# A change to a kernel

A Trainium2 kernel in Tile for eight cores. Each change is traced through the code before it is run; then its result is given, and at the end why.

## The inputs

From the reference program:

~~~python
D_MODEL = 1024
BATCH = 1
SEQ = 1024
DEPTH = 1
N_MIXERS = 2
N_LAYERS_A = (DEPTH + N_MIXERS - 1) // N_MIXERS
N_LAYERS_B = DEPTH // N_MIXERS
N_META = 16
D_RNN = D_MODEL
N_LRU_BLOCKS = 4
LRU_BLOCK = D_RNN // N_LRU_BLOCKS
CONV_WIDTH = 4
LRU_C = 8.0
HEAD_DIM = 64
N_Q_HEADS = D_MODEL // HEAD_DIM
N_KV_HEADS = 4
Q_PER_KV = N_Q_HEADS // N_KV_HEADS
WINDOW = 128
QKV_WIDTH = (N_Q_HEADS + 2 * N_KV_HEADS) * HEAD_DIM
N_BUCKETS = 32
MAX_EXACT = N_BUCKETS // 2
MAX_DISTANCE = WINDOW
N_EXPERTS = 64
TOP_K = 8
N_GROUPS = 8
TOPK_GROUPS = 4
D_EXPERT = 256
D_SHARED = 256
ROUTED_SCALE = 2.5
EXPERT_BLOCK = 256
ALPHA = (2 * DEPTH) ** 0.25
BETA = (8 * DEPTH) ** -0.25
LN_EPS = 1e-5
kernel_name = "hybrid_rglru_swa_sink_moe_deepnorm"
_drawn_inputs = setup_float32
def setup_float32(seed: int = 0) -> dict:
    key = jax.random.key(0)
    ks = jax.random.split(key, 24)
    f32 = jnp.float32
    nrm = lambda k, s, sc: jax.random.normal(k, s, f32) * sc
    u = jax.random.uniform(ks[8], (N_LAYERS_A, D_RNN), f32, minval=0.9, maxval=0.999)
    s8 = u ** (1.0 / LRU_C)
    a_param = jnp.log(s8) - jnp.log1p(-s8)
    return {
        "x": nrm(ks[0], (BATCH, SEQ, D_MODEL), 1.0),
        "meta_tokens": nrm(ks[1], (N_META, D_MODEL), 1.0),
        "rg_w_in": nrm(ks[2], (N_LAYERS_A, D_MODEL, 2 * D_RNN), D_MODEL ** -0.5),
        "rg_b_in": nrm(ks[3], (N_LAYERS_A, 2 * D_RNN), 0.01),
        "rg_conv_w": nrm(ks[4], (N_LAYERS_A, CONV_WIDTH, D_RNN), CONV_WIDTH ** -0.5),
        "rg_conv_b": nrm(ks[5], (N_LAYERS_A, D_RNN), 0.01),
        "rg_w_gates": nrm(ks[6], (N_LAYERS_A, N_LRU_BLOCKS, LRU_BLOCK, 2 * LRU_BLOCK), LRU_BLOCK ** -0.5),
        "rg_b_gates": nrm(ks[7], (N_LAYERS_A, N_LRU_BLOCKS, 2 * LRU_BLOCK), 0.01),
        "rg_a_param": a_param,
        "rg_w_out": nrm(ks[9], (N_LAYERS_A, D_RNN, D_MODEL), D_RNN ** -0.5 * BETA),
        "attn_w_qkv": nrm(ks[10], (N_LAYERS_B, D_MODEL, QKV_WIDTH), D_MODEL ** -0.5),
        "attn_sinks": nrm(ks[11], (N_LAYERS_B, N_Q_HEADS), 1.0),
        "attn_w_o": nrm(ks[12], (N_LAYERS_B, N_Q_HEADS * HEAD_DIM, D_MODEL), (N_Q_HEADS * HEAD_DIM) ** -0.5 * BETA),
        "rel_bias_table": nrm(ks[13], (N_BUCKETS, N_Q_HEADS), 0.5),
        "ln_gain": 1.0 + nrm(ks[14], (DEPTH, 2, D_MODEL), 0.02),
        "ln_bias": nrm(ks[15], (DEPTH, 2, D_MODEL), 0.02),
        "router_w": nrm(ks[16], (DEPTH, D_MODEL, N_EXPERTS), D_MODEL ** -0.5),
        "router_bias": nrm(ks[17], (DEPTH, N_EXPERTS), 0.01),
        "expert_w_gu": nrm(ks[18], (DEPTH, N_EXPERTS, D_MODEL, 2 * D_EXPERT), D_MODEL ** -0.5),
        "expert_w_down": nrm(ks[19], (DEPTH, N_EXPERTS, D_EXPERT, D_MODEL), D_EXPERT ** -0.5 * BETA),
        "shared_w_gu": nrm(ks[20], (DEPTH, D_MODEL, 2 * D_SHARED), D_MODEL ** -0.5),
        "shared_w_down": nrm(ks[21], (DEPTH, D_SHARED, D_MODEL), D_SHARED ** -0.5 * BETA),
    }
def setup_float32(seed=0):
    import zlib
    import numpy as np
    out = dict(_drawn_inputs(seed))
    spreads = {}
    factors = {'rg_b_gates': 16.76}
    for name, (base, spread) in spreads.items():
        noise = np.random.default_rng([zlib.crc32(name.encode()), seed]).standard_normal(out[name].shape)
        drawn = base * np.exp(spread * noise) if base else spread * noise
        out[name] = __import__('jax').numpy.asarray(drawn.astype(out[name].dtype))
    for name, factor in factors.items():
        out[name] = (out[name] * factor).astype(out[name].dtype)
    return out
def setup_inputs():
    return {k: jnp.asarray(v).astype(jnp.bfloat16) for k, v in setup_float32(0).items()}
~~~

## The kernel

This version passes the check below. Parts that the changes do not touch are left out, as marked.

~~~python
import concourse.bass as bass
from concourse.ap import dram_disjoint_views
from concourse import mybir
from concourse.libnrt import PhysicalAddress, get_dma_mask_from_physical, logical_to_physical_core_id
F16 = mybir.dt.float16
F32 = mybir.dt.float32
BF = mybir.dt.bfloat16
I32 = mybir.dt.int32
AF = mybir.ActivationFunctionType
OP = mybir.AluOpType
AX = mybir.AxisListType
P = 128
D = 1024
KD = 8
NC = 8
# ... lines 16 to 20 left out
EL = 8
# ... lines 22 to 33 left out
GROUPS = [list(range(8))]
# ... lines 35 to 44 left out
def kernel(tc, ins, outs):
# ... lines 46 to 52 left out
    class Ordered:
# ... lines 54 to 57 left out
        def __getattr__(self, op):
            f = getattr(self.eng, op)
            def call(*a_, **k_):
                i_ = f(*a_, **k_)
# ... lines 62 to 68 left out
    PE, DV, AC, GP = Ordered(nc.tensor), Ordered(nc.vector), Ordered(nc.scalar), Ordered(nc.gpsimd)
    def bulk_dma(o, i, window=4, gate=None):
        ins_ = nc.sync.dma_start(out=o, in_=i)
        if gate is not None:
            tc.add_manual_dep(ins_.ins, gate.ins.name, SYNC, reason="bulk gate")
        bulk.append(ins_)
        if len(bulk) > window:
            tc.add_manual_dep(ins_.ins, bulk[-1 - window].ins.name, SYNC, reason="bulk window")
        return ins_
    with (
        tc.tile_pool(name="const", bufs=1) as cp,
        tc.tile_pool(name="wts", bufs=1) as wp,
        tc.tile_pool(name="dram", bufs=1, space=bass.MemoryType.DRAM) as dr,
        tc.tile_pool(name="ps", bufs=1, space=bass.MemoryType.PSUM) as pp,
    ):
        def bank(shape, tag, dt=F32):
            return pp.tile(shape, dt, name="bank_" + tag, tag=tag, bufs=BANKS[tag])
        zero = cp.tile([P, D], BF, name="zero")
# ... lines 87 to 93 left out
        nc.vector.tensor_scalar(out=iota1[:], in0=iota_i[:], scalar1=1.0, scalar2=None, op0=OP.add)
# ... lines 95 to 98 left out
        ident = cp.tile([P, P], BF, name="ident")
        nc.vector.tensor_scalar(out=ident[:], in0=iota[:, 0:P], scalar1=pidx[:, 0:1], scalar2=None, op0=OP.is_equal)
# ... lines 101 to 103 left out
        h1all = dr.tile([1024, D], BF, name="h1all")
        acc = dr.tile([1024, D], BF, name="acc")
        hown = cp.tile([P, D], BF, name="hown")
        h1b = cp.tile([P, D], BF, name="h1b")
        lnp1 = cp.tile([P, 2, D], BF, name="lnp1")
        rb = cp.tile([P, 64], BF, name="rb")
        rw = cp.tile([P, KD, 64], BF, name="rw")
        wout = wp.tile([P, KD, D], BF, name="wout", tag="wo")
        gu_all = wp.tile([P, EL, KD, 512], BF, name="gu_all")
        dn_all = wp.tile([P, EL, 2, D], BF, name="dn_all")
        PAY = 2 * P + 4
        zsa = wp.tile([P, NC, 2 * P], BF, name="zsa", tag="sdn")
        zra = wp.tile([P, NC, 2 * P], BF, name="zra", tag="ln2")
        zrb = wp.tile([P, NC, PAY], BF, name="zrb", tag="sgu")
        lb = cp.tile([33, D], BF, name="lb")
        lq = cp.tile([4, 2, 256], BF, name="lq")
        sel4 = cp.tile([4, P], BF, name="sel4")
        perm = cp.tile([P, P], BF, name="perm")
        pavg = cp.tile([P, P], F32, name="pavg")
        exp4 = cp.tile([32, P], BF, name="exp4")
        gq = cp.tile([P, 2, 256], F32, name="gq")
        epst = cp.tile([P, 1], F32, name="epst")
        nc.gpsimd.memset(epst[:], EPS)
# ... lines 127 to 129 left out
        nc.gpsimd.tensor_scalar(out=identA[:], in0=ident[:], scalar1=AHI, scalar2=None, op0=OP.mult)
        identB = cp.tile([P, P], BF, name="identB")
        nc.gpsimd.tensor_scalar(out=identB[:], in0=ident[:], scalar1=ALO, scalar2=None, op0=OP.mult)
        GS = cp.tile([P, 2, 64], F32, name="GS")
        rbh = cp.tile([P, 64], F32, name="rbh")
        G = cp.tile([P, KD, 64], F32, name="G")
# ... lines 136 to 143 left out
        with pa_pool as pa:
            x = ins["x"][0]
            xs = gu_all[:, 6].rearrange("p k f -> p (k f)").rearrange("p (t d) -> p t d", d=D)
            zsb = pa.tile([P, NC, PAY], BF, name="zsb")
            xm = pa.tile([2 * PRE, D], BF, name="xm")
            win = gu_all[:, 7]
# ... lines 150 to 152 left out
            pid = nc.sync.partition_id()
# ... lines 154 to 162 left out
            for t in range(2):
                nc.scalar.dma_start(out=prowb[2 * t:2 * t + 2, :], in_=rows2(bin2[1 - t, bass.ds(pida // 2 * 256, 256)]))
            pidv = nc.vector.partition_id()
            pidp = nc.gpsimd.partition_id()
            blk = pid // 2
            half = pid % 2
            wv = ins["rg_w_in"][0].rearrange("(k p) f -> p k f", p=P)
            for i in range(3):
                bulk_dma(xs[:, i, :], x[bass.ds(half * HALF + i * P, P), :], **big)
            for q in range(2):
                bulk_dma(win[:, 4 * q:4 * q + 4, 0:2 * P], wv[:, 4 * q:4 * q + 4, bass.ds(blk * 256 + 1024, 256)], **big)
            bulk_dma(rw[:], ins["router_w"][0].rearrange("(k p) e -> p k e", p=P), **big)
            bulk_dma(xs[:, 3, :], x[bass.ds(half * HALF + 3 * P, P), :], **big)
            bulk_dma(wg[:], ins["rg_w_gates"][0, 0].rearrange("(k p) f -> p k f", p=P), **big)
            bulk_dma(win[:, :, 2 * P:], wv[:, :, bass.ds(blk * 256, 256)], **big)
            nc.scalar.dma_start(out=prow2[0:8, :], in_=rows2(ins["ln_gain"][0, 0]))
            nc.scalar.dma_start(out=prow2[8:16, :], in_=rows2(ins["ln_bias"][0, 0]))
            pre = [AC.preload_act_table_set("natural_log_exp_and_others")]
            bulk_dma(hown[:], x[bass.ds(half * HALF + pid // 2 * P, P), :], **big)
            wov = ins["rg_w_out"][0].rearrange("(k p) f -> p k f", p=P)
            for q in range(8):
                bulk_dma(wout[:, q, :], wov[:, q, :])
# ... lines 185 to 190 left out
            def load_expert(e, gate=None):
                g_ = gu_all[:, e]
                gv = ins["expert_w_gu"][0, e].rearrange("(k p) f -> p k f", p=P)
                for q in range(4):
                    bulk_dma(g_[:, 2 * q:2 * q + 2], gv[:, 2 * q:2 * q + 2], gate=gate)
                dv = ins["expert_w_down"][0, e].rearrange("(k p) f -> p k f", p=P)
                for q in range(2):
                    bulk_dma(dn_all[:, e, q], dv[:, q], gate=gate)
            load_expert(0)
            load_expert(1)
            hT = pa.tile([P, KD, L], BF, name="hT")
# ... lines 202 to 212 left out
            pwm = bank([P, 512], "a")
            def warm(n):
                for _ in range(n):
                    PE.matmul(pwm[:], zero[:, 0:P], zero[:, 0:512], start=True, stop=True)
# ... lines 217 to 219 left out
            DV.tensor_copy(half1[:, 0:1], flag[:, bass.ds(pidv % 2, 1)])
            DV.tensor_scalar(out=half1[:, 1:2], in0=half1[:, 0:1], scalar1=-1.0, scalar2=1.0, op0=OP.mult, op1=OP.add)
# ... lines 222 to 224 left out
            pt = bank([P, KD, 2, PRE], "t", BF)
            for k in range(KD):
                PE.transpose(pt[:, k].rearrange("p a b -> p (a b)"), xm[:, k * P:(k + 1) * P], ident[0:2 * PRE, 0:2 * PRE])
            DV.tensor_copy(hT[:, :, 0:PRE].unsqueeze(2), pt[:, :, bass.ds(pidv % 2, 1), :])
            pst = bank([P, 36], "m", BF)
            def load_tile(i):
                pt = bank([P, KD, P], "t", BF)
                for k in range(KD):
                    PE.transpose(pt[:, k, :], xs[:, i, k * P:(k + 1) * P], ident[:])
# ... lines 234 to 241 left out
            def params_b():
                PE.transpose(pst[:, 16:20], prowb[:], ident[0:4, 0:4])
                DV.tensor_copy(prm[:, 16:20], pst[:, 16:20])
            def params_a():
                PE.transpose(pst[:, 0:16], prow[:], ident[0:16, 0:16])
                DV.tensor_copy(prm[:, 0:16], pst[:, 0:16])
                AC.activation(sp[:, 0:2], ap_, AF.Abs)
                AC.activation(sp[:, 2:4], sp[:, 0:2], AF.Exp, scale=-1.0)
                AC.activation(sp[:, 4:6], sp[:, 2:4], AF.Ln, bias=1.0)
                AC.preload_act_table_set("exp_and_others")
                for j in range(2):
                    for k in range(4):
                        DV.tensor_scalar(out=diag[:, j, k, :], in0=ident[:], scalar1=prm[:, CW + 4 * j + k:CW + 1 + 4 * j + k], scalar2=None, op0=OP.mult)
            def params_c():
                DV.tensor_scalar(out=sp[:, 6:8], in0=ap_, scalar1=-1.0, scalar2=0.0, op0=OP.mult, op1=OP.max)
                DV.tensor_tensor(out=sp[:, 8:10], in0=sp[:, 4:6], in1=sp[:, 6:8], op=OP.add)
# ... lines 258 to 261 left out
            def xr_mm(c, j, pu):
                c0, c1 = chunks[c]
                for k in range(KD):
                    PE.matmul(pu, win[:, k, j * P:(j + 1) * P], hT[:, k, c0:c1], start=k == 0, stop=k == KD - 1)
            def xr_out(c, j, pu):
                c0, c1 = chunks[c]
                DV.tensor_scalar(out=xr[:, j, 3 + c0:3 + c1], in0=pu, scalar1=prm[:, BI + j:BI + 1 + j], scalar2=None, op0=OP.add)
            def conv(c, j):
                c0, c1 = chunks[c]
                pu = bank([P, c1 - c0], "y")
                for k in range(4):
                    PE.matmul(pu[:], diag[:, j, k, :], xr[:, j, c0 + k:c1 + k], start=k == 0, stop=k == 3)
                if c == 0 and j == 0:
                    AC.activation(xc[:, j, c0:c1], pu[:], AF.Identity, bias=prm[:, CB + j:CB + 1 + j])
                else:
                    DV.tensor_scalar(out=xc[:, j, c0:c1], in0=pu[:], scalar1=prm[:, CB + j:CB + 1 + j], scalar2=None, op0=OP.add)
            def gate_mm(c, j, t):
                cs = slice(*chunks[c])
                pg = bank([P, cs.stop - cs.start], "t")
                for kk in range(2):
                    PE.matmul(pg[:], wg[:, kk, t * 256 + j * P:t * 256 + (j + 1) * P], xc[:, kk, cs], start=kk == 0, stop=kk == 1)
                dst = a if t == 1 else bx
                AC.activation(dst[:, j, cs], pg[:], AF.Tanh, scale=0.5, bias=sp[:, 12 + 2 * t + j:13 + 2 * t + j])
                if t == 1:
                    AC.activation(a[:, j, cs], a[:, j, cs], AF.Exp, scale=sp[:, 10 + j:11 + j], bias=sp[:, 10 + j:11 + j])
# ... lines 287 to 294 left out
            def root(c, js):
                cs = slice(*chunks[c])
                AC.activation(a2[:, js, cs], a2[:, js, cs], AF.Sqrt, scale=-0.25, bias=sp[:, 16:17])
            def gate_fix(c, j):
                cs = slice(*chunks[c])
                DV.scalar_tensor_tensor(out=bx[:, j, cs], in0=bx[:, j, cs], scalar=1.0, in1=xc[:, j, cs], op0=OP.add, op1=OP.mult)
                if c == 0:
                    DV.tensor_scalar(out=bx[:, j, 0:PRE], in0=bx[:, j, 0:PRE], scalar1=half1[:, 1:2], scalar2=None, op0=OP.mult)
            def cum(c, j):
                cs = slice(*chunks[c])
                if c == 0:
                    DV.tensor_tensor_scan(out=ca[:, j, cs], data0=a[:, j, cs], data1=e1[:], initial=0.0, op0=OP.mult, op1=OP.add)
# ... lines 307 to 309 left out
            def y_mm(n):
                for _ in range(n):
# ... lines 312 to 315 left out
                    if k == 0:
                        py_[j] = bank([P, HALF], "g")
                    ymm.append(PE.matmul(py_[j][:], win[:, k, (2 + j) * P:(3 + j) * P], hT[:, k, PRE:], start=k == 0, stop=k == KD - 1))
# ... lines 319 to 321 left out
            pus = [bank([P, CH], "g")[:] for _ in range(2)]
# ... lines 323 to 338 left out
            PE.transpose(pst[:, 20:36], prow2[:], ident[0:16, 0:16])
            for j in range(2):
                pu = bank([P, L - CH], "g")[:]
# ... lines 342 to 361 left out
            Wb = pa.tile([P, KD, 64], F32, name="Wb")
# ... lines 363 to 370 left out
            for j in range(2):
                AC.activation(y[:, j, :], py_[j][:], AF.Gelu_apprx_tanh, bias=prm[:, BI + 2 + j:BI + 3 + j])
            ccm = tc.collective(replica_groups=GROUPS, shared_outs=[zra[:], zrb[:]], sems=2)
            cc = ccm.__enter__()
            def payload(q0, q1, j, zt_, src, E=DV, pv=pidv):
                zq = zt_[:].rearrange("p (q h) f -> p q h f", h=2)
                return E.tensor_tensor(out=zq[:, q0:q1, bass.ds(pv % 2, 1), j * P:(j + 1) * P].rearrange("p q h t -> p q (h t)"), in0=y[:, j, q0 * P:q1 * P].rearrange("p (q t) -> p q t", t=P), in1=src[:, j, PRE + q0 * P:PRE + q1 * P].rearrange("p (q t) -> p q t", t=P), op=OP.mult)
# ... lines 378 to 380 left out
            def hscan(c, j):
                cs = slice(*chunks[c])
                DV.tensor_tensor_scan(out=hs[:, j, cs], data0=a[:, j, cs], data1=bx[:, j, cs], initial=0.0 if c == 0 else hs[:, j, CH - 1:CH], op0=OP.mult, op1=OP.add)
# ... lines 384 to 395 left out
            na = cc.remote_dma_broadcast_einops(zra[:], zsa[:], remote_sem=cc.sems[0], rearrange="R p S t -> S p R t")
            DV.tensor_copy(zsf[:, :, P:], hs[:, :, L - 1].unsqueeze(1).to_broadcast([P, NC, 2]))
            plast = payload(0, 4, 1, zsb, hs)
            nb = cc.remote_dma_broadcast_einops(zrb[:].bitcast(F32), zsf, remote_sem=cc.sems[1], rearrange="R p S t -> S p R t")
            for k in range(KD):
                DV.tensor_scalar(out=G[:, k, :], in0=rw[:, k, :], scalar1=prm[:, 20 + k:21 + k], scalar2=None, op0=OP.mult)
            GP.tensor_tensor(out=Wb[:], in0=rw[:], in1=prm[:, 28:36].unsqueeze(2).to_broadcast([P, KD, 64]), op=OP.mult)
            DV.reduce_sum(GS[:, 0, :], G[:].rearrange("p k e -> p e k"), axis=AX.X)
            DV.reduce_sum(GS[:, 1, :], Wb[:].rearrange("p k e -> p e k"), axis=AX.X)
            GP.tensor_scalar(out=rbh[:], in0=rb[:], scalar1=0.5, scalar2=None, op0=OP.add)
            po = [bank([P, 512], "g") for _ in range(2)]
            GP.tensor_copy(sel4[:].rearrange("p (t c) -> p t c", c=4), ident[0:4, 0:4].unsqueeze(1).to_broadcast([4, 32, 4]))
            GP.tensor_copy(exp4[:].rearrange("p (t c) -> p t c", c=4), ident[0:32, 0:32].unsqueeze(2).to_broadcast([32, 32, 4]))
            GP.tensor_copy(perm[:].rearrange("p (t c) -> p t c", c=4), ident[:].rearrange("p (c t) -> p t c", c=4))
            def resid(q):
                for i_, idm in enumerate((identA, identB)):
                    PE.matmul(po[q][:], idm[:], hown[:, q * 512:(q + 1) * 512], start=i_ == 0, stop=False)
            def ln_bcast():
                for i_ in range(2):
                    for q in range(2):
                        h_ = slice(32 * i_, 32 * i_ + 1)
                        pb_ = bank([P, 512], "t")
                        PE.matmul(pb_[:], onesb[h_, :], lb[h_, q * 512:(q + 1) * 512], start=True, stop=True)
                        AC.copy(lnp1[:, i_, q * 512:(q + 1) * 512], pb_[:])
            ln_bcast()
            pS = bank([P, 2, 64], "m")
# ... lines 422 to 424 left out
            PE.matmul(pS[:].rearrange("p a e -> p (a e)"), onesf[:], GS[:].rearrange("p a e -> p (a e)"), start=True, stop=True)
            cc.wait_inc(cc.sems[0], na, acquire=[zra[:]])
            cc.wait_inc(cc.sems[1], nb, acquire=[zrb[:]])
            ccm.__exit__(None, None, None)
            hin = cp.tile([P, 4, 2], F32, name="hin")
            hini = DV.tensor_scalar(out=hin[:], in0=zrb[:].bitcast(F32).rearrange("p (b h) f -> p b h f", h=2)[:, :, 0, P:], scalar1=half1[:, 0:1], scalar2=None, op0=OP.mult)
            zT = cp.tile([P, KD, P], BF, name="zT")
            za4 = zra[:].rearrange("p (b h) f -> p b h f", h=2)
            zb4 = zrb[:].rearrange("p (b h) f -> p b h f", h=2)
            for k in range(KD):
                b_, j = k // 2, k % 2
                yca = za4[:, b_, bass.ds(pidv % 2, 1), j * P:(j + 1) * P].rearrange("p h f -> p (h f)")
                yhl = zb4[:, b_, bass.ds(pidv % 2, 1), j * P:(j + 1) * P].rearrange("p h f -> p (h f)")
                DV.scalar_tensor_tensor(out=zT[:, k, :], in0=yca, scalar=hin[:, b_, j:j + 1], in1=yhl, op0=OP.mult, op1=OP.add)
            def proj(q, ks):
                for k in ks:
                    PE.matmul(po[q][:], zT[:, k, :], wout[:, k, q * 512:(q + 1) * 512], start=False, stop=k == KD - 1)
            proj(0, range(KD))
            proj(1, range(4))
            for n in range(2):
                bulk_dma(accv[:, n, :], zero[:], gate=plast)
            load_expert(2, hini)
            for n in range(2, 5):
                bulk_dma(accv[:, n, :], zero[:], gate=hini)
        with tc.tile_pool(name="pm", bufs=1) as pm, tc.tile_pool(name="pw", bufs=2) as pw:
            identf = pm.tile([P, P], F32, name="identf")
            GP.tensor_copy(identf[:], ident[:])
# ... lines 452 to 467 left out
            DV.tensor_scalar(out=tid[:], in0=iota_i[:, 0:NC], scalar1=128.0, scalar2=-NOIDX, op0=OP.mult, op1=OP.add)
            DV.tensor_scalar(out=tid[:], in0=tid[:], scalar1=pidx[:, 0:1], scalar2=None, op0=OP.add)
            DV.tensor_copy(B[:, :, :, 0], tid[:].unsqueeze(2).to_broadcast([P, NC, EL]))
            zt = pm.tile([P, D], F32, name="zt", tag="zt")
            zTf = pm.tile([P, KD, P], F32, name="zTf", tag="zTf")
            st = pm.tile([P, 2, 6], F32, name="st0")
            lnw = wp.tile([P, D], F32, name="lnw", tag="wo")
            Wr = pm.tile([P, NC, EL], F32, name="Wr")
            h1views = dram_disjoint_views(h1all[:], 2)
            h1v = [v.rearrange("(r p) d -> p r d", p=P) for v in h1views]
            ptf = [None, None]
            pl = bank([P, 64], "a")
            def z_copy(q):
                sl = slice(q * 512, (q + 1) * 512)
                AC.copy(zt[:, sl], po[q][:])
                DV.bn_stats(st[:, q, :], po[q][:])
            def z_tr(q):
                ptf[q] = bank([P, 4, P], "t")
                for k in range(4):
                    PE.transpose(ptf[q][:, k, :], zt[:, (4 * q + k) * P:(4 * q + k + 1) * P], identf[:])
                AC.copy(zTf[:, 4 * q:4 * q + 4, :], ptf[q][:])
            def logits(q):
                for k in range(4 * q, 4 * q + 4):
                    PE.matmul(pl[:], zTf[:, k, :], G[:, k, :], start=k == 0, stop=k == KD - 1)
# ... lines 492 to 494 left out
            proj(1, range(7, KD))
            z_copy(1)
            AC.copy(SC[:], pS[:])
# ... lines 498 to 501 left out
            DV.bn_aggr(mv[:, 0:2], st[:].rearrange("p a b -> p (a b)"))
            DV.tensor_scalar(out=mv[:, 3:4], in0=mv[:, 1:2], scalar1=EPS, scalar2=None, op0=OP.add)
            GP.tensor_tensor(out=mv[:, 2:3], in0=mv[:, 3:4], in1=mhalf[:], op=OP.pow)
            DV.tensor_scalar(out=mv[:, 4:5], in0=mv[:, 0:1], scalar1=-1.0, scalar2=None, op0=OP.mult)
            ccm = tc.collective(replica_groups=GROUPS, shared_outs=[*h1views, Wr[:]], sems=3)
            cc = ccm.__enter__()
            nh = []
            sl = [slice(0, 512), slice(512, D), slice(512, 768), slice(768, D)]
            def ln_a(q):
                DV.scalar_tensor_tensor(out=lnw[:, sl[q]], in0=zt[:, sl[q]], scalar=mv[:, 0:1], in1=lnp1[:, 0, sl[q]], op0=OP.subtract, op1=OP.mult)
            def ln_b(q):
                DV.scalar_tensor_tensor(out=h1b[:, sl[q]], in0=lnw[:, sl[q]], scalar=mv[:, 2:3], in1=lnp1[:, 1, sl[q]], op0=OP.mult, op1=OP.add)
            def send_h1(q):
                nh.append(cc.remote_dma_broadcast_einops(h1v[q][:, :, sl[q]], h1b[:, sl[q]], remote_sem=cc.sems[q], repeat="R p d -> S p R d"))
# ... lines 516 to 520 left out
            lgi = DV.scalar_tensor_tensor(out=lg[:, 0, :], in0=SC[:, 0, :], scalar=mv[:, 4:5], in1=pl[:], op0=OP.mult, op1=OP.add)
            DV.scalar_tensor_tensor(out=lg[:, 1, :], in0=lg[:, 0, :], scalar=mv[:, 2:3], in1=SC[:, 1, :], op0=OP.mult, op1=OP.add)
            sc = pm.tile([P, 64], F32, name="sc")
            AC.activation(sc[:], lg[:, 1, :], AF.Tanh, scale=0.5)
            ln_b(2)
            ch = pm.tile([P, 8, 8], F32, name="ch")
            chf = ch[:].rearrange("p g e -> p (g e)")
            DV.scalar_tensor_tensor(out=chf, in0=sc[:], scalar=0.5, in1=rbh[:], op0=OP.mult, op1=OP.add)
            g8 = pm.tile([P, 8, 8], F32, name="g8")
            for g in range(8):
                DV.max(g8[:, g, :], ch[:, g, :])
            DV.tensor_scalar(out=sc[:], in0=sc[:], scalar1=0.5, scalar2=0.5, op0=OP.mult, op1=OP.add)
            gs = pm.tile([P, 8], F32, name="gs")
            DV.tensor_tensor(out=gs[:], in0=g8[:, :, 0], in1=g8[:, :, 1], op=OP.add)
            t8 = pm.tile([P, 8], F32, name="t8")
            DV.max(t8[:], gs[:])
            gm = pm.tile([P, 8], F32, name="gm")
            DV.tensor_scalar(out=gm[:], in0=gs[:], scalar1=t8[:, 3:4], scalar2=-1e30, op0=OP.is_lt, op1=OP.mult)
            cm = pm.tile([P, 8, 8], F32, name="cm")
            DV.tensor_tensor(out=cm[:], in0=ch[:], in1=gm[:].unsqueeze(2).to_broadcast([P, 8, 8]), op=OP.add)
            cmf = cm[:].rearrange("p g e -> p (g e)")
            e8 = pm.tile([P, 8], F32, name="e8")
            DV.max(e8[:], cmf)
            ws = pm.tile([P, 64], F32, name="ws")
            wsum = pm.tile([P, 2], F32, name="wsum")
            DV.scalar_tensor_tensor(out=ws[:], in0=cmf, scalar=e8[:, 7:8], in1=sc[:], op0=OP.is_ge, op1=OP.mult, accum_out=wsum[:, 0:1])
            DV.tensor_scalar(out=wsum[:, 1:2], in0=wsum[:, 0:1], scalar1=1e-20, scalar2=None, op0=OP.add)
            DV.reciprocal(wsum[:, 1:2], wsum[:, 1:2])
            W = pm.tile([P, 64], F32, name="W")
            wlast = DV.tensor_scalar(out=W[:], in0=ws[:], scalar1=wsum[:, 1:2], scalar2=2.5, op0=OP.mult, op1=OP.mult)
            ln_b(3)
            pgq = bank([P, 512], "t")
            PE.matmul(pgq[:], sel4[:], lq[:].rearrange("p a d -> p (a d)"), start=True, stop=True)
# ... lines 554 to 560 stand in the diff
            for n in range(5, 8):
                bulk_dma(accv[:, n, :], zero[:], gate=lgi if n < 6 else wlast)
            send_h1(1)
            cc.wait_inc(cc.sems[0], nh[0], acquire=[h1views[0]])
# ... lines 565 to 571 stand in the diff
                for k in range(KD):
                    PE.transpose(pth[:, k, :], h1b[:, k * P:(k + 1) * P], ident[:])
                AC.copy(h1T[:], pth[:])
            ssl = pm.tile([P, FE], F32, name="ssl")
            psg_ = []
            def shared_2(ks):
                if not psg_:
                    psg_.append(bank([P, 512], "t"))
                for k in ks:
                    PE.matmul(psg_[0][:], h1T[:, k, :], sgu[:, k, :], start=k == 0, stop=k == KD - 1)
            def shared_act():
                AC.activation(ssl[:], psg_[0][:, 0:FE], AF.Silu)
                DV.tensor_tensor(out=sact[:], in0=psg_[0][:, FE:], in1=ssl[:], op=OP.mult)
            def shared_3():
                psT = bank([P, 2, P], "m", BF)
                for f in range(2):
                    PE.transpose(psT[:, f, :], sact[:, f * P:(f + 1) * P], ident[:])
                AC.copy(sactT[:], psT[:])
            sactT = pm.tile([P, 2, P], BF, name="sactT")
            hy = wp.tile([P, 2, 4, 256], BF, name="hy", tag="ln2")
            h1q = hy[:, 0]
            ysh = hy[:, 1]
            def shared_4():
                for b_ in range(2):
                    py = bank([P, 2, 256], "y")
                    for q in range(2):
                        t0 = (2 * b_ + q) * 32
                        for f in range(2):
                            for c in range(4):
                                PE.matmul(py[32 * c:32 * c + 32, q, :], sactT[:, f, t0:t0 + 32], sdn[:, f, c * 256:(c + 1) * 256], start=f == 0, stop=f == 1, tile_position=(0, 32 * c))
                    (DV.tensor_copy if b_ else AC.copy)(ysh[:, 2 * b_:2 * b_ + 2], py[:])
# ... lines 603 to 607 left out
            ppos = bank([P, 2, 64], "m")
            PE.matmul(ppos[:, 0, :], tri[:], mkf, start=True, stop=False)
            for j in range(1, NC):
                PE.matmul(ppos[:, 0, j * EL:], ones[:], mkf[:, 0:(NC - j) * EL], start=False, stop=j == NC - 1)
            for s in range(NC):
                PE.matmul(ppos[:, 1, 0:EL], ones[:], mk[:, s, :], start=s == 0, stop=s == NC - 1)
            pos = pm.tile([P, NC, EL], F16, name="pos")
            posf = pos[:].rearrange("p s e -> p (s e)")
            DV.scalar_tensor_tensor(out=posf, in0=ppos[:, 0, :], scalar=1.0, in1=mkf, op0=OP.add, op1=OP.mult)
            tot = pm.tile([P, EL], F32, name="tot")
            AC.copy(tot[:], ppos[:, 1, 0:EL])
            cx = pm.tile([P, 6, EL], F32, name="cx")
            rndi = pm.tile([P, 1], I32, name="rndi")
            def lo_counts():
                DV.tensor_scalar(out=cx[:, 0], in0=tot[:], scalar1=float(CAP), scalar2=0.0, op0=OP.subtract, op1=OP.max)
                DV.tensor_scalar(out=cx[:, 1], in0=cx[:, 0], scalar1=1.0 / P, scalar2=63.5 / P, op0=OP.mult, op1=OP.add)
                DV.tensor_scalar(out=cx[:, 1], in0=cx[:, 1], scalar1=MAGIC, scalar2=MAGIC, op0=OP.add, op1=OP.subtract)
                DV.tensor_tensor_scan(out=cx[:, 2], data0=on8[:], data1=cx[:, 1], initial=0.0, op0=OP.mult, op1=OP.add)
                DV.tensor_tensor(out=cx[:, 3], in0=cx[:, 2], in1=cx[:, 1], op=OP.subtract)
                DV.tensor_copy(rndi[:], cx[:, 2, EL - 1:EL])
            lo = dict(mt=pm.tile([P, 2], F32, name="lomt"), idx=pm.tile([P, 2], I32, name="loidx"), xgT=pm.tile([P, KD, P], BF, name="loxgT"))
            loe = pm.tile([P, 1], I32, name="loe")
            def lo_plan_a(V):
# ... lines 631 to 634 left out
                V.tensor_scalar(out=cx[:, 4], in0=cx[:, 2], scalar1=rr[:, 0:1], scalar2=None, op0=OP.is_gt)
                V.scalar_tensor_tensor(out=cx[:, 4], in0=cx[:, 3], scalar=rr[:, 0:1], in1=cx[:, 4], op0=OP.is_le, op1=OP.mult)
                V.tensor_scalar(out=cx[:, 5], in0=cx[:, 3], scalar1=rr[:, 0:1], scalar2=float(P), op0=OP.subtract, op1=OP.mult)
                V.tensor_scalar(out=cx[:, 5], in0=cx[:, 5], scalar1=-float(CAP), scalar2=None, op0=OP.add)
                me = cx[:, 4].unsqueeze(1).to_broadcast([P, NC, EL])
                V.tensor_tensor(out=t3[:, 0], in0=pos[:], in1=cx[:, 5].unsqueeze(1).to_broadcast([P, NC, EL]), op=OP.add)
                V.tensor_tensor(out=t3[:, 0], in0=t3[:, 0], in1=me, op=OP.mult)
                V.tensor_tensor(out=t3[:, 1], in0=Wr[:], in1=me, op=OP.mult)
                yield
                V.reduce_sum(val[:, :, 0], t3[:, 0], axis=AX.X)
                V.tensor_copy(Bs[:, :, 0], tid[:])
                with nc.allow_low_precision("one nonzero term"):
                    V.reduce_sum(Bs[:, :, 1], t3[:, 1], axis=AX.X)
                yield
                V.tensor_tensor(out=cx[:, 0], in0=cx[:, 4], in1=iof[:], op=OP.mult)
                V.reduce_sum(ef[:], cx[:, 0], axis=AX.X)
                V.tensor_copy(loe[:], ef[:])
                V.tensor_scalar(out=rr[:], in0=rr[:], scalar1=1.0, scalar2=None, op0=OP.add)
                val16 = pm.tile([P, NC, 1], F16, name="loval16")
                V.tensor_copy(val16[:], val[:])
                yield
                A = pw.tile([P, NC, CMAIN], F16, name="A", tag="A", bufs=2)
                V.tensor_tensor(out=A[:, :, 0:CMAIN], in0=iota1[:, 0:CMAIN].unsqueeze(1).to_broadcast([P, NC, CMAIN]), in1=val16[:].to_broadcast([P, NC, CMAIN]), op=OP.is_equal)
                lo["ab"] = A, Bs
                yield
            def lo_plan_b(A, Bs, V, T, G_):
                pmt = bank([P, 2], "m")
                for s in range(NC):
                    T.matmul(pmt[:], A[:, s, 0:CMAIN], Bs[:, s, :], start=s == 0, stop=s == NC - 1)
                V.tensor_copy(lo["mt"][:], pmt[:])
                idx = lo["idx"]
                V.tensor_scalar(out=idx[:, 0:1], in0=lo["mt"][:, 0:1], scalar1=NOIDX, scalar2=1023.0, op0=OP.add, op1=OP.min)
                V.tensor_scalar(out=idx[:, 1:2], in0=lo["mt"][:, 0:1], scalar1=NOIDX, scalar2=None, op0=OP.add)
                lo["xg"] = gather(idx)[0]
            def lo_stage1(T, S):
                pt = bank([P, KD, P], "t", BF)
                for k in range(KD):
                    T.transpose(pt[:, k, :], lo["xg"][:, k * P:(k + 1) * P], ident[:])
                for q in range(2):
                    S.copy(lo["xgT"][:, 4 * q:4 * q + 4], pt[:, 4 * q:4 * q + 4])
            def indices(mt):
                idx = pw.tile([P, 2], I32, name="idx", tag="idx", bufs=12)
                DV.tensor_scalar(out=idx[:, 0:1], in0=mt[:, 0:1], scalar1=NOIDX, scalar2=1023.0, op0=OP.add, op1=OP.min)
                DV.tensor_scalar(out=idx[:, 1:2], in0=mt[:, 0:1], scalar1=NOIDX, scalar2=None, op0=OP.add)
                return idx
            def gather(idx):
                xg = pw.tile([P, D], BF, name="xg", tag="xg", bufs=5)
                gi = GP.indirect_dma_start(out=xg[:], out_offset=None, in_=h1all[:], in_offset=bass.IndirectOffsetOnAxis(ap=idx[:, 0:1], axis=0))
# ... lines 683 to 688 left out
            def plan_mm(e, A, pmt):
                for s in range(NC):
                    PE.matmul(pmt[:, 0, :], A[:, s, :], B[:, s, e, :], start=s == 0, stop=s == NC - 1)
# ... lines 692 to 697 left out
            def ov_mm(e, O, pmt):
                j = e % 4
                r = slice(32 * j, 32 * j + 32)
                for s in range(NC):
                    PE.matmul(pmt[r, 1, :], O[:, s, :], B[:, s, e, :], start=s == 0, stop=s == NC - 1, tile_position=(0, 32 * j))
# ... lines 703 to 709 left out
            def plan_ov(q):
# ... lines 711 to 713 left out
                DV.tensor_scalar(out=tk[:, 0:1], in0=mo[q][:, 0:1], scalar1=NOIDX, scalar2=None, op0=OP.add)
                return dict(ex=[4 * q + j for j in range(4)], mt=mo[q], idx=idx, xg=xg, tk=tk)
            def stage1(b):
                pt = bank([P, KD, P], "t", BF)
                for k in range(KD):
                    PE.transpose(pt[:, k, :], b["xg"][:, k * P:(k + 1) * P], ident[:])
                xgT = pw.tile([P, KD, P], BF, name="xgT", tag="xgT", bufs=2)
                for q in range(2):
                    AC.copy(xgT[:, 4 * q:4 * q + 4], pt[:, 4 * q:4 * q + 4])
                b["xgT"] = xgT
            def wsel(w, e, k):
                return w[:, e, k] if isinstance(e, int) else w[:, bass.ds(e, 1), k].rearrange("p o f -> p (o f)")
# ... lines 726 to 729 left out
            def stage2(b, tag="g", hook=None):
                pg = bank([P, 512], tag)
                for k in range(KD):
                    if k == 4 and hook:
                        hook()
                    for e, r, kw in parts(b):
                        PE.matmul(pg[r, :], b["xgT"][:, k, r], wsel(gu_all, e, k), start=k == 0, stop=k == KD - 1, **kw)
                sl_ = pw.tile([P, FE], F32, name="sl_", tag="sl", bufs=2)
                act = pw.tile([P, FE], BF, name="act", tag="act", bufs=2)
                AC.activation(sl_[:], pg[:, 0:FE], AF.Silu)
                DV.scalar_tensor_tensor(out=act[:], in0=pg[:, FE:], scalar=b["mt"][:, 1:2], in1=sl_[:], op0=OP.mult, op1=OP.mult)
                b["act"] = act
            def dedup(b):
                idx, tk = b["idx"], b["tk"]
                ptk = bank([P, P], "m")
                PE.matmul(ptk[:], tk[:, 0:1].to_broadcast([P, P]), identf[:], start=True, stop=True)
# ... lines 746 to 748 left out
                DV.scalar_tensor_tensor(out=junk[:], in0=ptk[:], scalar=tk[:, 0:1], in1=tril[:], op0=OP.is_equal, op1=OP.mult, accum_out=tk[:, 1:2])
                DV.tensor_scalar(out=tk[:, 2:3], in0=tk[:, 1:2], scalar1=0.0, scalar2=4096.0, op0=OP.is_gt, op1=OP.mult)
                DV.tensor_tensor(out=tk[:, 3:4], in0=tk[:, 2:3], in1=tk[:, 0:1], op=OP.add)
                DV.tensor_copy(idx[:, 1:2], tk[:, 3:4])
                b["same"] = same
            def stage3a(b):
                act = b["act"]
                pa_ = bank([P, 2, P], "a", BF)
                for f in range(2):
                    PE.transpose(pa_[:, f, :], act[:, f * P:(f + 1) * P], ident[:])
# ... lines 759 to 761 left out
            def stage3b(b):
                actT = b["actT"]
                yt = pw.tile([P, D], BF, name="yt", tag="yt", bufs=3)
                for q in range(2):
                    py = bank([P, 512], "y")
                    for f in range(2):
                        for e, r, kw in parts(b):
                            PE.matmul(py[r, :], actT[:, f, r], wsel(dn_all, e, f)[:, q * 512:(q + 1) * 512], start=f == 0, stop=f == 1, **kw)
                    if q == 0:
                        DV.tensor_copy(yt[:, 0:512], py[:])
                    else:
                        AC.copy(yt[:, 512:], py[:])
# ... lines 774 to 776 left out
            def stage4(b):
                yt = b["yt"]
                yd = pw.tile([P, D], BF, name="yd", tag="yt", bufs=3)
                for q in range(2):
                    pd = bank([P, 512], "y")
                    PE.matmul(pd[:], b["same"][:], yt[:, q * 512:(q + 1) * 512], start=True, stop=True)
                    if q == 0:
                        DV.tensor_copy(yd[:, 0:512], pd[:])
                    else:
                        AC.copy(yd[:, 512:], pd[:])
                b["yt"] = yd
                scatter(b)
            def scatter(b):
                GP.indirect_dma_start(out=acc[:], out_offset=bass.IndirectOffsetOnAxis(ap=b["idx"][:, 1:2], axis=0), in_=b["yt"][:], in_offset=None, compute_op=OP.add, bounds_check=1023, oob_is_err=False)
# ... lines 791 to 804 left out
            def make(bl, cl):
                pmt = bank([P, 2, 2], "m")
                for i in bl:
                    if isinstance(order[i], int):
                        plan_mm(order[i], As[i], pmt)
                for i in cl:
                    ov_mm(order[i], Os[i], pmt)
                for i in bl:
                    if isinstance(order[i], int):
                        blocks[i] = plan_b(order[i], pmt)
                for i in cl:
                    ov_copy(order[i], pmt)
                for i in bl:
                    if not isinstance(order[i], int):
                        blocks[i] = plan_ov(int(order[i][1]))
            pwm = bank([P, 512], "y")
            make_a(0)
            make([0], [])
            g0 = make_o(0)
            make_a(1)
            make_o(1)
            for e in range(3, EL):
                load_expert(e, g0)
            warm(4)
            make([1], [0])
            make_a(2)
            make_o(2)
            warm(4)
            stage1(blocks[0])
            make([2], [1, 2])
            warm(2)
            make_a(3)
# ... lines 837 to 849 stand in the diff
                pf[q] = bank([P, 256], tag)
                for i_, idm in enumerate((identA, identB)):
                    PE.matmul(pf[q][:], idm[:], h1q[:, q, :], start=i_ == 0, stop=False)
            def pf_sh(q):
                PE.matmul(pf[q][:], perm[:], ysh[:, q, :], start=False, stop=False)
            for i in range(nb_ + 1):
                cur = blocks[run[i]] if i < nb_ else None
                prev = blocks[run[i - 1]] if i > 0 else None
                prev2 = blocks[run[i - 2]] if i > 1 else None
                nxt = blocks[run[i + 1]] if i + 1 < nb_ else None
                if cur:
                    hook = None
                    if prev2 and "same" in prev2 and i < 9:
                        hook = lambda: stage4(prev2)
                    stage2(cur, hook=hook)
                if nxt:
                    stage1(nxt)
# ... lines 867 to 879 stand in the diff
                    make_a(n)
                for n in os_.get(i, ()):
                    make_o(n)
                if i == 4:
                    lo_counts()
                    lo_gen = lo_plan_a(DV)
                if 5 <= i <= 7:
                    for _ in range(2 if i == 5 else 1):
                        next(lo_gen)
                if i == 8:
                    pf_id(0)
# ... lines 891 to 902 stand in the diff
            for o in (PE, DV, AC, GP):
                o.on = False
            nr = nc.values_load(rndi[0:1, 0:1], min_val=0, max_val=64)
            with tc.For_i(0, nr, 1) as it:
                with tc.If(it > 0):
                    for _ in lo_plan_a(nc.vector):
                        pass
                    lo_plan_b(*lo["ab"], nc.vector, nc.tensor, nc.gpsimd)
                    lo_stage1(nc.tensor, nc.scalar)
                lo["ex"] = [nc.tensor.value_load(loe[0:1, 0:1], min_val=0, max_val=EL - 1)]
                stage2(lo, "y")
                stage3a(lo)
                stage3b(lo)
            rcw = wp.tile([P, 4, NC, 256], BF, name="rcw", tag="wo")
# ... lines 917 to 970 stand in the diff
~~~

## The check

Each version is built for the chip and then run in the instruction-level simulator with its race detector on. The run must end, and the outputs must be finite and agree with the reference within bounds. A version can fail by a data race, a semaphore race, a deadlock, NaN or inf, wrong values, a read of memory that it has not written, or a refusal by the build. The simulator fills memory that was never written with NaN and refuses most reads of bytes that still belong to an earlier tile. Tile gives a tile its slot at its first write; tiles of one tag take their slots in the order in which the code first writes them, while other ready work may be reordered; a deadlock over slots is found when the kernel is built. The race detector takes semaphore waits and drains, with what follows from them, as order. Queue order serves between TensorE's matmuls and transposes, except in the row-tile case below; on another engine it does not order a compute instruction's write after an earlier compute instruction's read, whatever the distance. It also counts as data races, when nothing orders them, two engines on one PSUM bank and 32-partition quadrant, reads included; two matmuls from different row tiles of one tiling mode into one bank and quadrant; and two Pool instructions in which different Q7 cores both read or both write the same 16 partitions, the cores being counted from each operand's start partition. A wait on an engine's compute instruction covers its earlier compute instructions. Most reads of SBUF or PSUM bytes last written under another tensor's name are refused, padding included.

## Change 1, to the kernel above

~~~diff
--- before.py
+++ after.py
@@ -554,7 +554,7 @@
             AC.copy(gq[:].rearrange("p a d -> p (a d)"), pgq[:])
             ppa = bank([P, P], "t")
             PE.matmul(ppa[:], exp4[:], exp4[:], start=True, stop=True)
-            AC.mul(pavg[:], ppa[:], 0.25)
+            AC.mul(pavg[:], ppa[:], 1.0 / D)
             pwm = bank([P, 512], "a")
             warm(9)
             nw = cc.remote_dma_broadcast_einops(Wr[:], W[:].rearrange("p (s e) -> p s e", s=NC), remote_sem=cc.sems[2], rearrange="R p S e -> S p R e")
@@ -565,7 +565,7 @@
             cc.wait_inc(cc.sems[1], nh[1], acquire=[h1views[1]])
             cc.wait_inc(cc.sems[2], nw, acquire=[Wr[:]])
             ccm.__exit__(None, None, None)
-            h1T = pm.tile([P, KD, P], BF, name="h1T")
+            h1T = pm.tile([P, KD, P], BF, name="h1T", tag="h1T")
             sact = pm.tile([P, FE], BF, name="sact")
             def shared_1():
                 pth = bank([P, KD, P], "t", BF)
@@ -837,13 +837,13 @@
             make_o(3)
             sgu = wp.tile([P, KD, 512], BF, name="sgu", tag="sgu")
             sdn = wp.tile([P, 2, D], BF, name="sdn", tag="sdn")
-            bulk_dma(h1q, h1all[:].rearrange("(s q t) (c d) -> s (t c) q d", s=NC, q=4, c=4)[bass.ds(pid, 1)].rearrange("o p q d -> (o p) q d"), gate=g0)
             sgv = ins["shared_w_gu"][0].rearrange("(k p) f -> p k f", p=P)
             for q in range(4):
                 bulk_dma(sgu[:, 2 * q:2 * q + 2], sgv[:, 2 * q:2 * q + 2], gate=g0)
             sdv = ins["shared_w_down"][0].rearrange("(k p) f -> p k f", p=P)
             for q in range(2):
                 bulk_dma(sdn[:, q], sdv[:, q], gate=g0)
+            bulk_dma(h1q, h1all[:].rearrange("(s q t) (c d) -> s (t c) q d", s=NC, q=4, c=4)[bass.ds(pid, 1)].rearrange("o p q d -> (o p) q d"), gate=g0)
             nb_ = len(order)
             pf = [None] * 4
             def pf_id(q, tag="g"):
@@ -867,13 +867,15 @@
                     if len(nxt["ex"]) > 1:
                         dedup(nxt)
                 if i == 9:
-                    shared_2(range(6))
+                    shared_2(range(4))
                 if i == 8:
                     lo_plan_b(*lo["ab"], DV, PE, GP)
                 if prev and i != 9:
                     stage3b(prev)
                 if cur:
                     stage3a(cur)
+                if i == 9:
+                    shared_2(range(4, 6))
                 if bs.get(i):
                     make(bs[i], cs_.get(i, ()))
                 for n in as_.get(i, ()):
@@ -891,12 +893,11 @@
                     stage4(prev)
                     shared_1()
                     stage3b(cur)
-                if i == 9:
-                    shared_2(range(6, 8))
-                    shared_act()
-                    pf_id(1)
+            shared_2(range(6, 8))
+            shared_act()
+            pf_id(1)
+            lo_stage1(PE, AC)
             shared_3()
-            lo_stage1(PE, AC)
             shared_4()
             for q in range(2):
                 pf_sh(q)
@@ -917,54 +918,64 @@
             accs = acc[:].rearrange("(s q t) (c d) -> q (t c) s d", s=NC, q=4, c=4)
             z2 = pm.tile([P, 4, 256], F32, name="z2", tag="zt")
             pwm2 = bank([P, 512], "y")
-            st2 = pm.tile([P, 4, 6], F32, name="st2")
+            sqj = pm.tile([P, 256], BF, name="sqj")
             sv = pm.tile([P, 4, 6], F32, name="sv")
-            h2 = pm.tile([P, 4, 256], BF, name="h2", tag="zTf")
-            fin = gu_all[:, 2:4].rearrange("p a k f -> p (a k f)").rearrange("p (q r d) -> p q r d", q=4, r=NC)
+            h2 = pm.tile([P, 4, 256], BF, name="h2", tag="h1T")
+            fs = sgu[:].rearrange("p k f -> p (k f)").rearrange("p (q r d) -> p q r d", q=2, r=NC)
+            fd = sdn[:].rearrange("p a d -> p (a d)").rearrange("p (r d) -> p r d", r=NC)
+            fz = lnp1[:].rearrange("p a d -> p (a d)").rearrange("p (r d) -> p r d", r=NC)
+            fin = [fs[:, 0], fs[:, 1], fd, fz]
             nc.scalar.activation(sv[:, 0, 5:6], epst[:], AF.Sqrt)
-            ccm = tc.collective(replica_groups=GROUPS, shared_outs=[*(rcw[:, q] for q in range(4)), *(fin[:, q] for q in range(4))], sems=8)
+            ccm = tc.collective(replica_groups=GROUPS, shared_outs=[*(rcw[:, q] for q in range(4)), *fin], sems=8)
             cc = ccm.__enter__()
             ns = [cc.remote_dma_broadcast_einops(rcw[:, q], accs[q], remote_sem=cc.sems[q], rearrange="R p S d -> S p R d") for q in range(4)]
             for q in range(4):
                 cc.wait_inc(cc.sems[q], ns[q], acquire=[rcw[:, q]])
-            V = nc.vector
+            for o in (PE, DV, AC):
+                o.on, o.prev = True, None
             for q in range(2, 4):
                 pf[q] = bank([P, 256], "t")
                 for i_, idm in enumerate((identA, identB)):
-                    nc.tensor.matmul(pf[q][:], idm[:], h1q[:, q, :], start=i_ == 0, stop=False)
-                nc.tensor.matmul(pf[q][:], perm[:], ysh[:, q, :], start=False, stop=False)
+                    PE.matmul(pf[q][:], idm[:], h1q[:, q, :], start=i_ == 0, stop=False)
+                PE.matmul(pf[q][:], perm[:], ysh[:, q, :], start=False, stop=False)
             for _ in range(3):
-                nc.tensor.matmul(pwm2[:], zero[:, 0:P], zero[:, 0:512], start=True, stop=True)
+                PE.matmul(pwm2[:], zero[:, 0:P], zero[:, 0:512], start=True, stop=True)
             def sums(q):
                 for r in range(NC):
-                    nc.tensor.matmul(pf[q][:], ident[:], rcw[:, q, r, :], start=False, stop=r == NC - 1)
-                V.bn_stats(st2[:, q, :], pf[q][:])
-                V.bn_aggr(sv[:, q, 0:2], st2[:, q, :])
-                V.scalar_tensor_tensor(out=sv[:, q, 1:2], in0=sv[:, q, 0:1], scalar=sv[:, q, 0:1], in1=sv[:, q, 1:2], op0=OP.mult, op1=OP.add)
+                    PE.matmul(pf[q][:], ident[:], rcw[:, q, r, :], start=False, stop=r == NC - 1)
+            def stats(q):
+                DV.reduce_sum(sv[:, q, 0:1], pf[q][:], axis=AX.X)
+                AC.activation(sqj[:], pf[q][:], AF.Square, accum_out=sv[:, q, 1:2])
+            def agg(q):
+                pv = bank([P, 2], "m")
+                PE.matmul(pv[:], pavg[:], sv[:, q, 0:2], start=True, stop=True)
+                DV.tensor_copy(sv[:, q, 2:4], pv[:])
+                DV.scalar_tensor_tensor(out=sv[:, q, 4:5], in0=sv[:, q, 2:3], scalar=sv[:, q, 2:3], in1=sv[:, q, 3:4], op0=OP.mult, op1=OP.subtract)
+                AC.activation(sv[:, q, 5:6], sv[:, q, 4:5], AF.Sqrt, scale=-1.0, bias=epst[:])
+                DV.scalar_tensor_tensor(out=z2[:, q], in0=pf[q][:], scalar=sv[:, q, 2:3], in1=gq[:, 0], op0=OP.subtract, op1=OP.mult)
             def norm(q):
-                pv = bank([P, 2], "m")
-                nc.tensor.matmul(pv[:], pavg[:], sv[:, q, 0:2], start=True, stop=True)
-                V.tensor_copy(sv[:, q, 2:4], pv[:])
-                V.scalar_tensor_tensor(out=sv[:, q, 4:5], in0=sv[:, q, 2:3], scalar=sv[:, q, 2:3], in1=sv[:, q, 3:4], op0=OP.mult, op1=OP.subtract)
-                nc.scalar.activation(sv[:, q, 5:6], sv[:, q, 4:5], AF.Sqrt, scale=-1.0, bias=epst[:])
-                V.scalar_tensor_tensor(out=z2[:, q], in0=pf[q][:], scalar=sv[:, q, 2:3], in1=gq[:, 0], op0=OP.subtract, op1=OP.mult)
-                V.reciprocal(sv[:, q, 5:6], sv[:, q, 5:6])
-                V.scalar_tensor_tensor(out=h2[:, q], in0=z2[:, q], scalar=sv[:, q, 5:6], in1=gq[:, 1], op0=OP.mult, op1=OP.add)
+                DV.reciprocal(sv[:, q, 5:6], sv[:, q, 5:6])
+                DV.scalar_tensor_tensor(out=h2[:, q], in0=z2[:, q], scalar=sv[:, q, 5:6], in1=gq[:, 1], op0=OP.mult, op1=OP.add)
+            sums(0)
+            stats(0)
             for q in range(4):
-                sums(q)
+                agg(q)
                 norm(q)
+                if q < 3:
+                    sums(q + 1)
+                    stats(q + 1)
             for arm in tc.SwitchCoreId([mybir.EngineType.Pool], n=256):
                 lg_ = arm.logical
                 rank = lg_ % NC
                 phys = [logical_to_physical_core_id(lg_ - rank + r, arm.node_id_4 & 1, trn_type="TRN2") for r in range(NC)]
                 dst = PhysicalAddress.from_phys(phys[0])
                 for q in range(4):
-                    cc.remote_dma(fin[:, q, rank, :], h2[:, q], remote_sem=cc.sems[4 + q], pid=dst.pnc, routing_id=dst.rid, dma_engine_mask=get_dma_mask_from_physical(phys[rank], phys[0]))
+                    cc.remote_dma(fin[q][:, rank, :], h2[:, q], remote_sem=cc.sems[4 + q], pid=dst.pnc, routing_id=dst.rid, dma_engine_mask=get_dma_mask_from_physical(phys[rank], phys[0]))
                 if rank == 0:
                     for q in range(4):
-                        cc.wait_inc(cc.sems[4 + q], sum(get_dma_mask_from_physical(p_, phys[0]).bit_count() for p_ in phys), acquire=[fin[:, q]])
+                        cc.wait_inc(cc.sems[4 + q], sum(get_dma_mask_from_physical(p_, phys[0]).bit_count() for p_ in phys), acquire=[fin[q]])
             ccm.__exit__(None, None, None)
             ov = out[0].rearrange("(h b q t) (c d) -> q h (t c) b d", h=2, b=4, q=4, c=4)
             for q in range(4):
                 for h in range(2):
-                    nc.sync.dma_start(out=ov[q, h], in_=fin[:, q].rearrange("p (b h) d -> p b h d", h=2)[:, :, h, :])
+                    nc.sync.dma_start(out=ov[q, h], in_=fin[q].rearrange("p (b h) d -> p b h d", h=2)[:, :, h, :])
~~~

### Trace

1. Hunks in order.
 - `pavg` scale goes from 0.25 to `1.0 / D`.
 - `h1T` gets the explicit tag "h1T" in `pm`.
 - The `h1q` load moves behind the six `sgu`/`sdn` loads in the bulk chain.
 - At i=9, `shared_2(range(6))` becomes `range(4)`, with `range(4, 6)` after `stage3a(cur)`.
 - `shared_2(range(6, 8))`, `shared_act()` and `pf_id(1)` move behind the loop, and `lo_stage1` moves ahead of `shared_3` (banks "t", "g", "m").
 - In the tail, `st2` goes and `sqj` comes; `h2` moves from tag "zTf" to "h1T"; `fin` moves from `gu_all` to `sgu`, `sdn` and `lnp1`; ordering is switched on for PE, DV and AC; `bn_stats`/`bn_aggr` become a row sum and a Square with `accum_out`; `norm` splits into `agg` and `norm`.

2. Do the new statistics agree with the new scale? `exp4` copies each of 32 identity columns four times, so `exp4.T @ exp4` is 1 where two partitions share t, over four c. With `1.0 / D`, `pavg` sums four partitions and divides by 1024. `sv[:, q, 0:1]` is a sum of 256 values and `sv[:, q, 1:2]` a sum of 256 squares, so 4*256 = 1024 terms give the mean m and E[x²]. Then `sv4 = m*m - E[x²]`, which is minus the variance, and Sqrt with `scale=-1.0, bias=epst` gives sqrt(var+eps). The old path formed mean²+var per quarter and averaged by 0.25, the same quantity. `pavg` has no other printed reader. 1/1024 is a power of two, so exact. Values agree.

3. Are the operands of `stats` legal? `DV.reduce_sum(sv[:, q, 0:1], pf[q][:], axis=AX.X)` has one PSUM input and an fp32 SBUF output. The Square reads PSUM and writes bf16 `sqj` in SBUF and an fp32 accumulator; the Trainium skill's activation-table page says the accumulator output adds the fp32 results along the free dimension, so bf16 rounding of `sqj` does not enter the sum. `sqj` is [P,256], matching `pf[q]`, and nobody reads it. It adds 512 bytes against 96 for `st2`, a small growth.

4. Can the row sum and the Square collide in the bank of `pf[q]`? They are two engines reading one bank, and the PSUM page counts reads against reads. Both go through the one tile `pf[q]`, and Tile serializes any same-bank pair of two engines within a tensor. The later DVE read in `agg`, `in0=pf[q][:]`, is also on that tile. `sums(q + 1)` writes another tile, hence another bank. No conflict remains.

5. Who writes each column of `sv` before its read? Columns 0 and 1 are written in `stats(q)` before the matmul in `agg(q)`; 2:4 by the copy of `pv`; 4 by the subtract; 5 by Sqrt, then `reciprocal` in `norm`. The early Sqrt writes only `sv[:, 0, 5:6]`, overwritten later. First trip: `stats(0)`, `agg(0)`, `norm(0)`, `sums(1)`, `stats(1)`. Middle, q=2: `agg(2)`, `norm(2)`, `sums(3)`, `stats(3)`. Last, q=3: `agg(3)`, `norm(3)`, with no further sum. Every q is covered once.

6. Does the forced order make a cycle? `o.on, o.prev = True, None`; the class lines that use them are left out. Taken as program order per engine: PE runs pf[2], pf[3], warm-up, sums0, pavg0, sums1. DV runs reduce0, copy pv, subtract, z2, reciprocal, h2, reduce1. AC runs Square0, Sqrt0, Square1. pavg0 needs reduce0 and Square0, both needing only sums0. Sqrt0 needs DV's subtract, which needs pavg0. Square1 needs sums1, behind pavg0 on PE. All edges go forward. A single "m" slot is enough: `pv` of q+1 follows the copy of q. pf[2] and pf[3] take "t" as before, in the same order. No cycle.

7. Do the new `fin` views fit? `sgu` is 8*512 = 4096 elements, split into 2*8*256 = 4096. `sdn` and `lnp1` are 2*1024 = 2048 = 8*256. So `fin[q][:, rank, :]` is [128,256], as is `h2[:, q]`; the output view splits 8 into b=4, h=2. Shapes match.

8. Could a peer write core 0's `sgu`, `sdn` or `lnp1` while core 0 still reads them? The readers are `shared_2` (`sgu`, last k=7), `shared_4` (`sdn`), and `ln_a`/`ln_b` (`lnp1`). All stand ahead of `tc.collective(... *fin], sems=8)` in the code, and all three tiles are named in `shared_outs`, which is what the ready signals to peers depend on. `lnp1` is last read by `ln_b(3)`; nothing printed reads it later. `sgu` and `sdn` have no later sharer of their tags. A further question is bytes never written on ranks 1 to 7, which store `fin` with no wait. There `sgu` was filled by four loads, `sdn` by two, `lnp1` by four copies (2 by 2 halves), all under those same names. The local stores read written, finite bytes.

9. Do the semaphores still match? Eight are requested; 0 to 3 serve `rcw`, 4 to 7 serve `fin`. Each `remote_dma` uses `4 + q`, each wait on rank 0 sums the engine masks of all eight senders, and `acquire=[fin[q]]` names the view then stored. Unchanged counts.

10. Slot of `h2`: tag "h1T" holds 8*128*2 = 2048 bytes for `h1T` and 4*256*2 = 2048 for `h2`. The last read of `h1T` is `shared_2(range(6, 8))` behind the block loop; the first write of `h2` is `norm(0)`, later in code and dependent on everything after it. `shared_1`, which writes `h1T`, precedes too. All four q of `h2` are written before being sent.

11. Shared-expert moves. At i=9, k runs 0..3, then 4..5 behind `stage3a`, and 6..7 after the loop; start is at k=0 only, stop at 7, in one "t" tile `psg_[0]`. Is another "t" tile starved meanwhile? At i=10, if it exists, the printed work is `stage3b(prev)` on "y"; then `shared_act` reads `psg_` and frees it before `lo_stage1` takes "t". The bodies of `order` and the schedules are left out, but `stage1(nxt)` stands before the first `shared_2` at i=9. Placing `pf_id(1)` after the loop takes its "g" slot later, when the last `stage2` tile has been read by Silu and the multiply, which can only relax the rotation. `sact` is written by `shared_act` before `shared_3`.

12. `lo_stage1` ahead of `shared_3`: it needs `lo["xg"]`, gathered at i=8 by `lo_plan_b`. That gather is behind no instruction that needs `shared_3`, so there is no cycle. `lo["xgT"]` is complete before the `For_i` reads it.

13. The `h1q` move: its destination `hy` shares "ln2" with `zra`, whose reads by `zT` are long past. `sgu` and `sdn` replace `zrb` and `zsa`, used up by the first collective. The window edge goes to the fifth-earlier bulk load, always backwards. `h1q` is first read by `pf_id(0)` at i=8. This closes.

14. No fault is found. The riskiest access is the peers' write into core 0's `sgu`, `sdn` and `lnp1`, closed by `shared_outs=[*(rcw[:, q] for q in range(4)), *fin]` over readers that all come earlier; second is the paired PSUM read in `stats`, closed by the shared tile. What stays open is the unprinted ordering class and bank counts. The forecast is a pass.

Verdict before the run: it passes the check (chance of passing: 82 in 100).

### Result

The version passed the check.

## Why change 1 passed

A near version read memory that it had not written, or went out of bounds:

~~~text
concourse.bass_interp.WorkerFailure: Worker process crashed during simulation: 2 (exit code 1), 3 (exit code 1), 4 (exit code 1), 5 (exit code 1), 6 (exit code 1), 7 (exit code 1), 8 (exit code 1)
Worker 2 raised RuntimeError: Attempt to read data for sbuf tensor fin01_1816 (id: 235) accessed memory that's potentially conflicting with
- sgu_881 (line 838, id: 126)
(The other workers' errors are in this exception's `raised`, and on stderr.)
~~~

From that version to this one:

~~~diff
--- before.py
+++ after.py
@@ -922,8 +922,8 @@
             sv = pm.tile([P, 4, 6], F32, name="sv")
             h2 = pm.tile([P, 4, 256], BF, name="h2", tag="h1T")
-            fin01 = wp.tile([P, 2, NC, 256], BF, name="fin01", tag="sgu")
-            fin2 = wp.tile([P, NC, 256], BF, name="fin2", tag="sdn")
-            fin3 = pm.tile([P, NC, 256], BF, name="fin3", tag="zTf")
-            fin = [fin01[:, 0], fin01[:, 1], fin2[:], fin3[:]]
+            fs = sgu[:].rearrange("p k f -> p (k f)").rearrange("p (q r d) -> p q r d", q=2, r=NC)
+            fd = sdn[:].rearrange("p a d -> p (a d)").rearrange("p (r d) -> p r d", r=NC)
+            fz = lnp1[:].rearrange("p a d -> p (a d)").rearrange("p (r d) -> p r d", r=NC)
+            fin = [fs[:, 0], fs[:, 1], fd, fz]
             nc.scalar.activation(sv[:, 0, 5:6], epst[:], AF.Sqrt)
             ccm = tc.collective(replica_groups=GROUPS, shared_outs=[*(rcw[:, q] for q in range(4)), *fin], sems=8)
~~~

The place most likely to break is the final store, `in_=fin[q].rearrange(...)`. It runs on every core, but the `cc.remote_dma` pushes all go to `phys[0]`, so only rank 0 receives result bytes. The other seven cores store whatever those bytes already hold.

The rule comes from the check: most reads of SBUF or PSUM bytes last written under another tensor's name are refused. Here `fs` and `fd` are views of `sgu` and `sdn`, which their `bulk_dma` loads fill under those names. `fz` is a view of `lnp1`, filled by the `AC.copy` in `ln_bcast`. On ranks 1 to 7 the store therefore reads written, finite bytes under their own names.

The near version instead allocated `fin01`, `fin2` and `fin3` as new tiles. No instruction on ranks 1 to 7 wrote them. Seven workers, 2 to 8, crashed, and worker 2's message names a read of `fin01_1816` that conflicts with `sgu_881`. Worker 1 is absent from the list and is likely rank 0. `fin2` and `fin3` likely carried the same fault, but no message prints that.

Reuse stays safe because the last uses of `sgu`, `sdn` and `lnp1` precede the collective whose `shared_outs` lists `*fin`. The smaller risk, the paired reads in `stats`, is closed by the single tile `pf[q]`, whose same-bank accesses Tile serializes.

On a chip. No chip run of this version is shown, and a pass in the simulator leaves that open.

The trace in hindsight. The forecast was right. Step 8 decided it: it asked what ranks 1 to 7 store, and found the bytes written "under those same names".

Step 8 also says those ranks "store `fin` with no wait". Their arms announce nothing, but a dependent after the join waits for the largest count, and the join pads theirs.

Step 13 is false in "the window edge goes to the fifth-earlier bulk load". The append comes first, so `bulk[-1 - window]` with window 4 is the fourth-earlier. Its "used up by the first collective" is also wrong for `zrb`: `hin` and `zT` read it after that collective's `__exit__`, though still long before `sgu` is loaded.

Step 6 is false in "both needing only sums0". By step 4's own rule the row sum and the Square on `pf[0]` are serialized, so Square0 also waits for reduce0; that edge goes forward too, so no cycle follows.

Steps 6 and 11 rested on the left-out `Ordered` body, `BANKS` and schedules. The result settles for this run the open doubts over ordering, bank counts and the rewritten statistics.

To carry over. When a landing buffer moves onto memory that another tile held, and every core reads it though only one receives data, check which name last wrote those bytes on each non-receiving core. A view of the old tile keeps the name; a new tile of the same tag does not.
